# A change to a kernel

A Trainium2 kernel in raw Bass for eight cores. Each change is traced through the code before it is run; then its result is given, and at the end why.

## The inputs

From the reference program:

~~~python
D_MODEL = 1024
BATCH = 8
SEQ = 2048
DEPTH = 4
DEC_BATCH = 128
DEC_SEQ = 4
PAST_LEN = 16384
PAGE_SIZE = 128
N_MIXERS = 2
N_CONV = (DEPTH + 1) // 2
N_POOL = DEPTH // 2
CONV_W = 3
POOL_WINDOWS = (2, 4, 8, 16)
N_POOL_GROUPS = len(POOL_WINDOWS)
POOL_GROUP = D_MODEL // N_POOL_GROUPS
POOL_HIST = max(POOL_WINDOWS) - 1
D_FF = 2816
N_NORMS = 6
EPS = 1e-6
kernel_name = "macaron_conv_pool_hybrid_step"
def setup_inputs(seed: int = 0) -> dict:
    key = jax.random.key(seed)
    ks = jax.random.split(key, 14)
    f32 = jnp.float32
    nrm = lambda k, shape, sc: jax.random.normal(k, shape, f32) * sc
    return {
        "x_prompt": nrm(ks[0], (BATCH, SEQ, D_MODEL), 1.0),
        "x_sample": nrm(ks[1], (DEC_BATCH, DEC_SEQ, D_MODEL), 1.0),
        "state_conv": nrm(ks[2], (N_CONV, DEC_BATCH, CONV_W - 1, D_MODEL), 1.0),
        "state_pool": nrm(ks[3], (N_POOL, DEC_BATCH, POOL_HIST, D_MODEL), 1.0),
        "norm_gains": 1.0 + nrm(ks[4], (DEPTH, N_NORMS, D_MODEL), 0.1),
        "ffn_w_gate": nrm(ks[5], (DEPTH, 2, D_MODEL, D_FF), D_MODEL ** -0.5),
        "ffn_w_up": nrm(ks[6], (DEPTH, 2, D_MODEL, D_FF), D_MODEL ** -0.5),
        "ffn_w_down": nrm(ks[7], (DEPTH, 2, D_FF, D_MODEL), D_FF ** -0.5),
        "conv_w_in": nrm(ks[8], (N_CONV, D_MODEL, 3 * D_MODEL), D_MODEL ** -0.5),
        "conv_kernel": nrm(ks[9], (N_CONV, CONV_W, D_MODEL), CONV_W ** -0.5),
        "conv_w_out": nrm(ks[10], (N_CONV, D_MODEL, D_MODEL), D_MODEL ** -0.5),
        "pool_w_group": nrm(ks[11], (N_POOL, N_POOL_GROUPS, POOL_GROUP, POOL_GROUP), POOL_GROUP ** -0.5),
        "pool_scale": 1.0 + nrm(ks[12], (N_POOL, D_MODEL), 0.1),
    }
~~~

## The kernel

This version passes the check below. Parts that the changes do not touch are left out, as marked.

~~~python
import collections
import numpy as np
import concourse.bass as bass
import concourse.mybir as mybir
from concourse.bass_utils import run_bass_kernel_spmd
F32 = mybir.dt.float32
BF16 = mybir.dt.bfloat16
AF = mybir.ActivationFunctionType
ALU = mybir.AluOpType
D = 1024
DFF = 2816
NCH = 8
NFC = 22
SEQ = 2048
# ... lines 15 to 36 stand in the diff
        self.eng = {}
        for name in ("pe", "act", "dve", "pool", "sp"):
            self.eng[name] = dict(sem=nc.alloc_semaphore("s_" + name), count=0, waited={}, ops=[])
        self.lastw = {}
# ... lines 41 to 46 left out
        self.table = "silu"
# ... lines 48 to 58 left out
    def op(self, eng, fn, reads=(), writes=(), cost=500.0, dma_sem=None, final=False, table=None):
        e = self.eng[eng]
        deps = {}
        def add(tok):
            if tok is None:
                return
            k = tok[0].num
            if k not in deps or deps[k][1] < tok[1]:
                deps[k] = tok
# ... lines 68 to 74 left out
        for k, (sem, val) in deps.items():
            if eng == "pe" and sem is e["sem"]:
# ... lines 77 to 110 left out
    def emit(self):
        nc = self.nc
        finals = list(self.final_tokens.values())
        class FirstWait:
# ... lines 115 to 117 left out
            def __getattr__(self, name):
# ... lines 119 to 121 left out
                def g(*a, **k):
                    ins = attr(*a, **k)
                    if self._pend is not None and hasattr(ins, "_wait_ge"):
                        s_, v_ = self._pend
                        self._pend = None
                        ins._wait_ge(s_, v_)
                    return ins
                return g
        def replay(name, h):
            px = FirstWait(h)
            for waits, fn, inc in self.eng[name]["ops"]:
# ... lines 133 to 159 left out
    def op(self, eng, fn, reads=(), writes=(), **kw):
        self.items.append(("ops", [(eng, fn, list(reads), list(writes), kw)]))
# ... lines 162 to 169 left out
class Sched:
# ... lines 171 to 173 left out
        self.P = P
        self.chains = []
        self.done = set()
# ... lines 177 to 179 left out
    def step(self, ch, forced):
        P = self.P
        kind, what = ch.items[0]
# ... lines 183 to 189 left out
        else:
            if not forced:
                eng, fn, reads, writes, kw = what[0]
# ... lines 193 to 201 left out
    def pump(self):
        for ch in self.chains:
            while ch.items and self.step(ch, False):
                pass
        self.chains = [c for c in self.chains if c.items]
    def force(self):
        for ch in self.chains:
            if not ch.items:
                continue
            kind, what = ch.items[0]
# ... lines 212 to 218 left out
    def require(self, marker):
        self.pump()
        while marker not in self.done:
            self.force()
# ... lines 223 to 226 left out
def build_program():
    nc = bass.Bass("TRN2", target_bir_lowering=False)
    P = Prog(nc)
    S = Sched(P)
# ... lines 231 to 235 left out
    params_d = nc.dram_tensor("params", [128, 256], F32, kind="ExternalInput").ap()
    y_o = nc.dram_tensor("y_o", [NT, 128, TW], F32, kind="ExternalOutput").ap()
    cs_p = nc.dram_tensor("cs_p", [2, 128, NCH * 2], F32, kind="ExternalOutput").ap()
    cs_s = nc.dram_tensor("cs_s", [2, 128, NCH * NSQ * 2], F32, kind="ExternalOutput").ap()
    ps_p = nc.dram_tensor("ps_p", [2, 128, NCH * HIST], F32, kind="ExternalOutput").ap()
    ps_n = nc.dram_tensor("ps_n", [2, 128, NCH * NSM], F32, kind="ExternalOutput").ap()
# ... lines 242 to 250 stand in the diff
    sa = nc.alloc_sbuf_tensor("sa", [128, 2, TS], F32)
    rs = nc.alloc_sbuf_tensor("rs", [128, NXS, TS], F32)
    params = nc.alloc_sbuf_tensor("params_sb", [128, 256], F32)
    ones_bf = nc.alloc_sbuf_tensor("ones_bf", [128, 128], BF16)
    epst = nc.alloc_sbuf_tensor("epst", [128, 2], F32)
    ZW = 2 + NPL + NSQ * 6
    zfw = nc.alloc_sbuf_tensor("zf", [128, 2 * ZW], F32)
    zf = [zfw[:, i * ZW:(i + 1) * ZW] for i in range(2)]
    tb = nc.alloc_sbuf_tensor("tb", [128, 2, TS], F32)
    zc = nc.alloc_sbuf_tensor("zc", [128, NCH, 2], F32)
    chist = nc.alloc_sbuf_tensor("chist", [128, NCH, NSQ * 2], F32)
    poolh = nc.alloc_sbuf_tensor("poolh", [128, NCH, HIST], F32)
    pw = nc.alloc_sbuf_tensor("pw", [128, 2048], BF16)
    samp = nc.alloc_sbuf_tensor("samp", [128, NCH * NSM], F32)
    psamp = samp[:, :].rearrange("p (c k) -> p c k", c=NCH)
    csamp = samp[:, 0:NCH * NSQ * 2].rearrange("p (c k) -> p c k", c=NCH)
    invc = nc.alloc_sbuf_tensor("invc", [128, 4, 16], F32)
    tmpf = nc.alloc_sbuf_tensor("tmpf", [128, 2, 16], F32)
    psa = [nc.alloc_psum_tensor(f"psa{i}", [128, 512], F32) for i in range(4)]
    pso = [nc.alloc_psum_tensor(f"pso{i}", [128, 512], F32) for i in range(3)]
    pss = nc.alloc_psum_tensor("pss", [128, 512], F32)
    ring_sem = [P.dma_sem(f"ring{i}") for i in range(RING)]
    xl_sem = [P.dma_sem(f"xl{i}") for i in range(NXS)]
    xst_sem = [P.dma_sem(f"xst{i}") for i in range(NXS)]
    us_sem = [P.dma_sem(f"us{i}") for i in range(2)]
    misc_sem = P.dma_sem("misc")
    chist_sem = P.dma_sem("chist")
    csp_sem = P.dma_sem("csp")
    css_sem = P.dma_sem("css")
# ... lines 280 to 282 left out
    pw_sem = P.dma_sem("pw")
    cnt = {"psa": 0, "pso": 0, "q": 0, "chain": 0}
    def next_psa():
        i = cnt["psa"] % 4
        cnt["psa"] += 1
        return i
    def next_pso():
        i = cnt["pso"] % 3
        cnt["pso"] += 1
        return i
    SUBS = []
    for l in range(N_LAYERS):
# ... lines 295 to 303 stand in the diff
    b_ = 0
    for si, (kind, l, s_) in enumerate(SUBS):
        wbase.append(b_)
# ... lines 307 to 313 stand in the diff
    ws = {"issued": 0, "rel": set(), "ptr": 0}
    def issue_slots(upto):
        while ws["issued"] < min(upto, len(order)):
            i = ws["issued"]
            s = i % RING
            P.op("pool", lambda g, s=s, i=i: g.dma_start(out=ring[:, s, :], in_=wstream[order[i]]),
                 writes=[("slot", s)], dma_sem=ring_sem[s], cost=9000.0)
            ws["issued"] += 1
    def release(idxs):
        ws["rel"].update(idxs)
        while ws["ptr"] in ws["rel"]:
# ... lines 325 to 331 stand in the diff
            S.require(("accfree", acc_n["freed"]))
        return acc_free.popleft()
    def acc_give(a):
        acc_free.append(a)
        S.done.add(("accfree", acc_n["freed"]))
        acc_n["freed"] += 1
    def akeys(a, lo=0, hi=TW):
        return [("acc", a, c) for c in range(lo // TS, (hi - 1) // TS + 1)]
    def hkeys(t, cs=range(NCH)):
        return [("h", c, t) for c in cs]
    def xkeys(s, cs=range(NCH)):
        return [("xs", s, c) for c in cs]
    def gcol(l, n, c):
        return (l * 6 + n) * 8 + c
    def v4(ap):
# ... lines 347 to 352 stand in the diff
    P.op("dve", lambda v: v.memset(epst[:, 1:2], 4.0 * EPS), writes=[("eps",)], cost=100.0)
    for g in range(4):
        w = 2 << g
        P.op("dve", lambda v, g=g, w=w: v.memset(invc[:, g, :], 1.0 / w), writes=[("invc", g)], cost=100.0)
        for i in range(min(w - 1, HIST)):
            P.op("dve", lambda v, g=g, i=i: v.memset(invc[:, g, i:i + 1], 1.0 / (i + 1)), writes=[("invc", g)], cost=100.0)
# ... lines 359 to 406 stand in the diff
        W = HIST + npr
        UW = 2 * W
# ... lines 409 to 415 stand in the diff
        aw = lambda lo, hi: [("accof", t, c) for c in range(lo // TS, (hi - 1) // TS + 1)]
        uk = lambda i: ("pu", t, i)
        ak = ("pa", t)
        hk = lambda i: ("phs", t, i)
        zk = [("zf", 0), ("zf", 1)]
# ... lines 421 to 424 left out
        if smp:
            for g in range(2):
                ch.op("sp", lambda h, g=g: h.dma_start(out=acf(H[g], 2 * SW), in_=spool[j, :, g * 2 * SW:(g + 1) * 2 * SW]),
                      writes=[hk(g)] + aw(H[g], H[g] + 2 * SW), dma_sem=us_sem[g], cost=3000.0)
        def windows(src, srck, dst2, tot, w, wn):
            sh = 1
            i = 0
            while sh < w:
                dst, dk = dst2[i % 2]
# ... lines 434 to 440 stand in the diff
            return src, srck
        for g in range(4):
            w = 2 << g
# ... lines 444 to 446 left out
            uks = [uk(ui if not smp else 0)]
            ch.op("pool", lambda g_, u=u, g=g: g_.tensor_copy(out=u()[:, :, 0:HIST], in_=poolh[:, 2 * g:2 * g + 2, :]),
                  reads=[("poolh", g)], writes=uks + first, cost=260.0)
            for i in range(2):
                c = 2 * g + i
                gc_ = gcol(l, 2, c)
# ... lines 453 to 474 stand in the diff
                          reads=wk + [("invc", g)], writes=[("tmpf", i)], cost=120.0)
                    ch.op("dve", lambda v, u=u, g=g, i=i: v.tensor_tensor(out=hT[:, t, 2 * g + i, 0:HIST], in0=tmpf[:, i, 0:HIST], in1=u()[:, i, HIST:2 * HIST], op=ALU.subtract),
                          reads=[("tmpf", i)] + uks, writes=[("h", 2 * g + i, t)], cost=120.0)
            if smp:
                hb = g % 2
                us = lambda hb=hb: pair(H[hb], SW)
                usk = [hk(hb)]
                us4 = lambda hb=hb, i=0: acf(H[hb] + i * SW, SW).rearrange("p (s k) -> p s k", k=19)
                for i in range(2):
# ... lines 484 to 490 stand in the diff
                          reads=usk, writes=[("samp",)], cost=260.0)
                As = lambda: pair(A0, SW)
                Bs = lambda: zfl(2 * SW, SW)
                wins, wsk = windows(us, usk, [(As, [ak]), (Bs, zk)], SW, w, 2)
# ... lines 495 to 501 stand in the diff
                    g2 = g + 2
                    ch.op("sp", lambda h, g2=g2, hb=hb: h.dma_start(out=acf(H[hb], 2 * SW), in_=spool[j, :, g2 * 2 * SW:(g2 + 1) * 2 * SW]),
                          writes=usk, dma_sem=us_sem[hb], cost=3000.0)
        ch.mark(("winend", si, t))
        wsk_all = [uk(0), uk(1), ak, hk(0), hk(1)]
        for dc in range(NCH):
            g, dsub = dc // 2, dc % 2
            box = {}
# ... lines 510 to 516 stand in the diff
            ch.items.append(("pool_out", (box, fp, g, dc, sc, t, a_of, wsk_all)))
        if smp:
            ch.op("sp", lambda h: h.dma_start(out=ps_n[j], in_=samp[:, :]),
                  reads=[("samp",)], dma_sem=psn_sem, final=True, cost=3000.0)
            ch.op("sp", lambda h: h.dma_start(out=ps_p[j], in_=poolh[:].rearrange("p c k -> p (c k)")),
                  reads=[("poolh", g) for g in range(4)], dma_sem=psp_sem, final=True, cost=3000.0)
# ... lines 523 to 527 left out
    def start_of(ch):
        kind, what = ch.items[0]
        if kind != "ops":
            return 0.0
        eng, fn, reads, writes, kw = what[0]
        return max(P.ready(resolve(reads), resolve(writes)), P.free[eng]) - S.AHEAD[eng]
    S.start_of = start_of
    step0 = S.step
    def step(ch, forced):
        kind, what = ch.items[0]
        if kind == "pool_out":
            box, fp, g, dc, sc, t, a_of, wsk_all = what
            io = cnt["pso"] % 3
            reads = hkeys(t, (2 * g, 2 * g + 1)) + [("pw",)]
            if not forced:
# ... lines 543 to 552 stand in the diff
            ch.items[0] = ("ops", [(e_, f_, resolve(r_), resolve(w_), k_) for e_, f_, r_, w_, k_ in what])
            ok = step0(ch, forced)
            if not ok:
                ch.items[0] = ("ops", what)
            return ok
        return step0(ch, forced)
    S.step = step
# ... lines 560 to 565 stand in the diff
        if k >= NXS:
            ch.need(("chain", k - NXS))
        src = x_in if si <= 0 else xd
        ch.op("sp", lambda h: h.dma_start(out=xs[:, s, :, :], in_=src[t].rearrange("p (c k) -> p c k", c=NCH)),
              reads=[("xd", t)] if si > 0 else [], writes=xkeys(s), dma_sem=xl_sem[s], cost=8000.0)
        hold = {}
        def a_of():
            return hold["a"]
        def take():
            hold["a"] = amap[t]
        if si >= 0:
            ch.need(("fin", si, t))
            ch.call(take)
            nxt = SUBS[si + 1] if si + 1 < len(SUBS) else None
            to_pool = nxt is not None and nxt[0] == "pool"
# ... lines 581 to 587 stand in the diff
                si += 1
                nxt = SUBS[si + 1]
            def give():
                acc_give(amap[t])
# ... lines 592 to 594 left out
            ch.op("sp", lambda h: h.dma_start(out=dst[t].rearrange("p (c k) -> p c k", c=NCH), in_=xs[:, s, :, :]),
                  reads=xkeys(s), writes=[("xd", t)], dma_sem=xst_sem[s], final=nxt is None, cost=8000.0)
# ... lines 597 to 605 left out
    def run_outs(n):
        for _ in range(min(n, len(outs))):
            outs.popleft()()
            S.pump()
    def slot_ready(idx):
        while ws["issued"] <= idx:
            assert outs, ("slot not loaded", idx, ws)
            run_outs(1)
    def ffn(si, groups):
        kind, l, s_ = SUBS[si]
# ... lines 616 to 621 left out
        for k, ts in enumerate(sets_of[si]):
            units += [(base[si] + k * NFC, gi, t, t == ts[-1]) for gi in range(ng) for t in ts]
        if si + 1 < len(SUBS) and SUBS[si + 1][0] == "pool":
            P.op("pool", lambda g: g.dma_start(out=pw[:], in_=wstream[wbase[si + 1], :, 0:2048]), writes=[("pw",)], dma_sem=pw_sem, cost=8000.0)
        for t in range(NT):
            make_chain(si, t)
# ... lines 628 to 633 stand in the diff
                idx = b0 + gs[gi] + jj
                s = idx % RING
                slot_ready(idx)
# ... lines 637 to 675 stand in the diff
                        if gi == ng - 1:
                            S.done.add(("fin", si, t))
                outs.append(out)
# ... lines 679 to 791 stand in the diff
    issue_slots(RING)
    for j in range(2):
        P.op("sp", lambda h, j=j: h.dma_start(out=ps_old[j], in_=sold[j, :, 4:HIST, :]), dma_sem=h2h_sem, final=True, cost=3000.0)
    for si, (kind, l, s_) in enumerate(SUBS):
# ... lines 796 to 839 left out
def kernel(x_prompt, x_sample, state_conv, state_pool, norm_gains, ffn_w_gate, ffn_w_up, ffn_w_down,
# ... lines 841 to 843 left out
    ws = build_wstream(f(ffn_w_gate), f(ffn_w_up), f(ffn_w_down), f(conv_w_in), f(conv_w_out), f(pool_w_group))
    pr = build_params(f(norm_gains), f(conv_kernel), f(pool_scale))
    in_maps = []
# ... lines 847 to 853 stand in the diff
        in_maps.append({"x_in": xt, "sconv": np.ascontiguousarray(sc).reshape(2, 128, NCH * NSQ * 2),
                        "spool": sp.reshape(2, 128, NCH * SW),
                        "sold": np.ascontiguousarray(state_pool[:, b0:b0 + NSQ]), "wstream": ws, "params": pr})
# ... lines 857 to 862 left out
    y_sample = np.empty((128, 4, D), np.float32)
    ncp = np.empty((2, 8, 2, D), np.float32)
    ncs = np.empty((2, 128, 2, D), np.float32)
    npp = np.empty((2, 8, HIST, D), np.float32)
    nps = np.empty((2, 128, HIST, D), np.float32)
# ... lines 868 to 876 stand in the diff
        nps[:, b0:b0 + NSQ, 0:HIST - 4] = r["ps_old"]
        nps[:, b0:b0 + NSQ, HIST - 4:] = r["ps_n"].reshape(2, 128, NCH, NSQ, 4).transpose(0, 3, 4, 2, 1).reshape(2, NSQ, 4, D)
    return (y_prompt, y_sample, ncp, ncs, npp, nps)
~~~

## The check

Each version is built for the chip and then run in the instruction-level simulator with its race detector on. The run must end, and the outputs must be finite and agree with the reference within bounds. A version can fail by a data race, a semaphore race, a deadlock, NaN or inf, wrong values, a read of memory that it has not written, or a refusal by the build. The simulator fills memory that was never written with NaN and refuses most reads of bytes that still belong to an earlier tile. The race detector takes semaphore waits and drains, with what follows from them, as order. Queue order serves between TensorE's matmuls and transposes, except in the row-tile case below; on another engine it does not order a compute instruction's write after an earlier compute instruction's read, whatever the distance. It also counts as data races, when nothing orders them, two engines on one PSUM bank and 32-partition quadrant, reads included; two matmuls from different row tiles of one tiling mode into one bank and quadrant; and two Pool instructions in which different Q7 cores both read or both write the same 16 partitions, the cores being counted from each operand's start partition. A wait on an engine's compute instruction covers its earlier compute instructions. Most reads of SBUF or PSUM bytes last written under another tensor's name are refused, padding included.

## Change 1, to the kernel above

~~~diff
--- before.py
+++ after.py
@@ -15,22 +15,30 @@
 NSQ = 16
 NSM = NSQ * 4
 NTOK = SEQ + NSM
-TS = 352
-NT = 6
+TS = 424
+NT = 5
 LAST = NT - 1
 NPL = SEQ - LAST * TS
 HIST = 15
 SW = NSQ * 19
 RING = 8
 SLOTW = 3072
-NXS = 3
+NXS = 2
+NACC = 5
 EPS = 1e-6
 N_CORES = 8
 N_LAYERS = 4
 N_SLOTS = 4 * 44 + 2 * 11 + 2 * 1
 TW = NCH * TS
-MM_NS = 149.0
 TABLE_NS = 1283.0
+def mm_ns(w):
+    return 2.4 + w / 2.4
+def dve_ns(n):
+    return 160.0 + n / 0.96
+def act_ns(n):
+    return 172.0 + n / 1.2
+def pool_ns(n):
+    return 154.0 + 2.27 * n
 class Prog:
     def __init__(self, nc):
         self.nc = nc
@@ -242,9 +250,9 @@
     ps_old = nc.dram_tensor("ps_old", [2, NSQ, HIST - 4, D], F32, kind="ExternalOutput").ap()
     xd = nc.dram_tensor("xd", [NT, 128, TW], F32, kind="Internal").ap()
     hT = nc.alloc_sbuf_tensor("hT", [128, NT, NCH, TS], BF16)
-    acc = nc.alloc_sbuf_tensor("acc", [128, NT, TW], F32)
-    accb = acc.bitcast(BF16).reshape([128, NT, 2, NCH, TS])
-    acc4 = acc.reshape([128, NT, NCH, TS])
+    acc = nc.alloc_sbuf_tensor("acc", [128, NACC, TW], F32)
+    accb = acc.bitcast(BF16).reshape([128, NACC, 2, NCH, TS])
+    acc4 = acc.reshape([128, NACC, NCH, TS])
     xs = nc.alloc_sbuf_tensor("xs", [128, NXS, NCH, TS], F32)
     ring = nc.alloc_sbuf_tensor("ring", [128, RING, SLOTW], BF16)
     gt = nc.alloc_sbuf_tensor("gt", [128, 2, 4, TS], BF16)
@@ -295,9 +303,9 @@
         SUBS.append(("ffn", l, 0))
         SUBS.append(("conv" if l % 2 == 0 else "pool", l, 0))
         SUBS.append(("ffn", l, 1))
-    ALL = [tuple(range(NT))]
-    HALVES = [tuple(range(NT // 2)), tuple(range(NT // 2, NT))]
-    sets_of = [HALVES if l % 2 else ALL for kind, l, s_ in SUBS]
+    HALVES = [tuple(range((NT + 1) // 2)), tuple(range((NT + 1) // 2, NT))]
+    LATE = [tuple(range(NT // 2)), tuple(range(NT // 2, NT))]
+    sets_of = [LATE if l % 2 and s_ else HALVES for kind, l, s_ in SUBS]
     wbase = []
     base = []
     order = []
@@ -307,7 +315,7 @@
         base.append(len(order))
         n = {"ffn": NFC, "conv": 11, "pool": 1}[kind]
         if kind != "pool":
-            for _ in (sets_of[si] if kind == "ffn" else ALL):
+            for _ in HALVES:
                 order += range(b_, b_ + n)
         b_ += n
     assert b_ == N_SLOTS
@@ -325,7 +333,7 @@
             ws["rel"].discard(ws["ptr"])
             ws["ptr"] += 1
         issue_slots(ws["ptr"] + RING)
-    acc_free = collections.deque(range(NT))
+    acc_free = collections.deque(range(NACC))
     acc_n = {"freed": 0, "taken": 0}
     def acc_take():
         if not acc_free:
@@ -347,6 +355,8 @@
         return ap.rearrange("p (s k) -> p s k", k=4)
     def npr_of(t):
         return TS if t < LAST else NPL
+    def wid(t):
+        return TS if t < LAST else NPL + NSM
     P.op("sp", lambda h: h.dma_start(out=params[:], in_=params_d), writes=[("params",)], dma_sem=misc_sem, cost=3000.0)
     P.op("dve", lambda v: v.memset(ones_bf[:], 1.0), writes=[("ones",)], cost=100.0)
     P.op("dve", lambda v: v.memset(epst[:, 0:1], EPS), writes=[("eps",)], cost=100.0)
@@ -359,48 +369,52 @@
     issue_slots(1)
     amap = {}
     def ch_square(ch, src_fn, skeys_fn, t):
+        w = wid(t)
         for half in range(2):
             cs = range(half * 4, half * 4 + 4)
-            ch.op("act", lambda a, half=half: a.activation(out=hT[:, t, half * 4:half * 4 + 4, :], in_=src_fn(half), func=AF.Square),
-                  reads=skeys_fn(cs), writes=hkeys(t, cs), cost=1370.0)
+            ch.op("act", lambda a, half=half: a.activation(out=hT[:, t, half * 4:half * 4 + 4, 0:w], in_=src_fn(half), func=AF.Square),
+                  reads=skeys_fn(cs), writes=hkeys(t, cs), cost=act_ns(4 * w))
     def ch_stats(ch, t, s, half):
+        w = wid(t)
         def f(pe):
             for c in range(NCH):
-                mm = pe.matmul(pss[:, 0:TS], lhsT=ones_bf[:], rhs=hT[:, t, c, :], start=(c == 0), stop=(c == NCH - 1))
+                mm = pe.matmul(pss[:, 0:w], lhsT=ones_bf[:], rhs=hT[:, t, c, 0:w], start=(c == 0), stop=(c == NCH - 1))
             return mm
         sc = (4.0 if half else 1.0) / D
         ei = 1 if half else 0
         ch.group([
-            ("pe", f, hkeys(t) + [("ones",)], [("pss",)], dict(cost=8 * MM_NS)),
-            ("act", lambda a: a.activation(out=pss[:, 0:TS], in_=pss[:, 0:TS], func=AF.Ln, scale=sc, bias=epst[:, ei:ei + 1]),
-             [("pss",), ("eps",)], [("pss",)], dict(cost=530.0, table="lnexp")),
-            ("act", lambda a: a.activation(out=rs[:, s, :], in_=pss[:, 0:TS], func=AF.Exp, scale=-0.5),
-             [("pss",)], [("rs", s)], dict(cost=460.0, table="lnexp")),
+            ("pe", f, hkeys(t) + [("ones",)], [("pss",)], dict(cost=8 * mm_ns(w))),
+            ("act", lambda a: a.activation(out=pss[:, 0:w], in_=pss[:, 0:w], func=AF.Ln, scale=sc, bias=epst[:, ei:ei + 1]),
+             [("pss",), ("eps",)], [("pss",)], dict(cost=act_ns(w) + 65.0, table="lnexp")),
+            ("act", lambda a: a.activation(out=rs[:, s, 0:w], in_=pss[:, 0:w], func=AF.Exp, scale=-0.5),
+             [("pss",)], [("rs", s)], dict(cost=act_ns(w), table="lnexp")),
         ])
     def ch_post(ch, l, n, t, s, a_of, half, split):
-        ch_square(ch, lambda hf: acc4[:, a_of(), hf * 4:hf * 4 + 4, :], lambda cs: [("accof", t, c) for c in cs], t)
+        w = wid(t)
+        ch_square(ch, lambda hf: acc4[:, a_of(), hf * 4:hf * 4 + 4, 0:w], lambda cs: [("accof", t, c) for c in cs], t)
         ch_stats(ch, t, s, half)
         for hf in range(2):
             for c in range(hf * 4, hf * 4 + 4):
                 gc_ = gcol(l, n, c)
                 ch.op("dve", lambda v, c=c, gc_=gc_: v.scalar_tensor_tensor(
-                    out=acc4[:, a_of(), c, :], in0=acc4[:, a_of(), c, :], scalar=params[:, gc_:gc_ + 1], in1=rs[:, s, :],
+                    out=acc4[:, a_of(), c, 0:w], in0=acc4[:, a_of(), c, 0:w], scalar=params[:, gc_:gc_ + 1], in1=rs[:, s, 0:w],
                     op0=ALU.mult, op1=ALU.mult),
-                    reads=[("accof", t, c), ("rs", s), ("params",)], writes=[("accof", t, c)], cost=560.0)
+                    reads=[("accof", t, c), ("rs", s), ("params",)], writes=[("accof", t, c)], cost=dve_ns(w) + 40.0)
             cs = range(hf * 4, hf * 4 + 4)
             eng = "dve" if (split and hf == 1) else "pool"
             ch.op(eng, lambda g_, hf=hf: g_.tensor_tensor(
-                out=xs[:, s, hf * 4:hf * 4 + 4, :], in0=xs[:, s, hf * 4:hf * 4 + 4, :], in1=acc4[:, a_of(), hf * 4:hf * 4 + 4, :], op=ALU.add),
-                reads=xkeys(s, cs) + [("accof", t, c) for c in cs], writes=xkeys(s, cs), cost=1550.0 if eng == "dve" else 3100.0)
+                out=xs[:, s, hf * 4:hf * 4 + 4, 0:w], in0=xs[:, s, hf * 4:hf * 4 + 4, 0:w], in1=acc4[:, a_of(), hf * 4:hf * 4 + 4, 0:w], op=ALU.add),
+                reads=xkeys(s, cs) + [("accof", t, c) for c in cs], writes=xkeys(s, cs), cost=dve_ns(4 * w) if eng == "dve" else pool_ns(4 * w))
     def ch_pre(ch, l, n, t, s):
-        ch_square(ch, lambda hf: xs[:, s, hf * 4:hf * 4 + 4, :], lambda cs: xkeys(s, cs), t)
+        w = wid(t)
+        ch_square(ch, lambda hf: xs[:, s, hf * 4:hf * 4 + 4, 0:w], lambda cs: xkeys(s, cs), t)
         ch_stats(ch, t, s, False)
         for c in range(NCH):
             gc_ = gcol(l, n, c)
             ch.op("dve", lambda v, c=c, gc_=gc_: v.scalar_tensor_tensor(
-                out=hT[:, t, c, :], in0=xs[:, s, c, :], scalar=params[:, gc_:gc_ + 1], in1=rs[:, s, :],
+                out=hT[:, t, c, 0:w], in0=xs[:, s, c, 0:w], scalar=params[:, gc_:gc_ + 1], in1=rs[:, s, 0:w],
                 op0=ALU.mult, op1=ALU.mult),
-                reads=[("xs", s, c), ("rs", s), ("params",)], writes=[("h", c, t)], cost=560.0)
+                reads=[("xs", s, c), ("rs", s), ("params",)], writes=[("h", c, t)], cost=dve_ns(w) + 40.0)
     def ch_pool(ch, l, si, t, s, a_of):
         j = l // 2
         npr = npr_of(t)
@@ -409,7 +423,8 @@
         smp = t == LAST
         U = [0, UW] if not smp else [0, 0]
         A0 = 2 * UW if not smp else UW
-        H = [A0 + 2 * SW, A0 + 4 * SW]
+        AW = 2 * max(W, SW)
+        H = [A0 + AW, A0 + AW + 2 * SW]
         acf = lambda lo, n: acc[:, a_of(), lo:lo + n]
         pair = lambda lo, w_: acf(lo, 2 * w_).rearrange("p (i k) -> p i k", k=w_)
         zfl = lambda n, w_: zfw[:, 0:n].rearrange("p (i k) -> p i k", k=w_)
@@ -434,7 +449,7 @@
                 lo = 2 * sh - 1
                 ch.op("pool", lambda g_, dst=dst, src=src, lo=lo, sh=sh, tot=tot: g_.tensor_tensor(
                     out=dst()[:, :, lo:tot], in0=src()[:, :, lo:tot], in1=src()[:, :, lo - sh:tot - sh], op=ALU.add),
-                    reads=srck, writes=dk, cost=250.0 + 4.0 * tot)
+                    reads=srck, writes=dk, cost=pool_ns(2 * tot))
                 src, srck = dst, dk
                 sh *= 2
                 i += 1
@@ -453,22 +468,22 @@
                 ch.op("dve", lambda v, u=u, i=i, c=c, gc_=gc_, npr=npr: v.scalar_tensor_tensor(
                     out=u()[:, i, HIST:HIST + npr], in0=xs[:, s, c, 0:npr], scalar=params[:, gc_:gc_ + 1], in1=rs[:, s, 0:npr],
                     op0=ALU.mult, op1=ALU.mult),
-                    reads=[("xs", s, c), ("rs", s), ("params",)], writes=uks, cost=560.0)
+                    reads=[("xs", s, c), ("rs", s), ("params",)], writes=uks, cost=dve_ns(npr) + 40.0)
             ch.op("pool", lambda g_, u=u, g=g, npr=npr: g_.tensor_copy(out=poolh[:, 2 * g:2 * g + 2, :], in_=u()[:, :, npr:npr + HIST]),
                   reads=uks, writes=[("poolh", g)], cost=260.0)
-            firsta = aw(A0, A0 + 2 * (SW if smp else W)) if g == 0 else []
+            firsta = aw(A0, A0 + AW) if g == 0 else []
             A = lambda: pair(A0, W)
             B = lambda: zfl(UW, W)
             if g == 0:
                 ch.op("pool", lambda g_, A=A, u=u, W=W: g_.tensor_tensor(out=A()[:, :, 1:W], in0=u()[:, :, 1:W], in1=u()[:, :, 0:W - 1], op=ALU.add),
-                      reads=uks, writes=[ak] + firsta, cost=250.0 + 4.0 * W)
+                      reads=uks, writes=[ak] + firsta, cost=pool_ns(2 * W))
                 win, wk = A, [ak]
             else:
                 win, wk = windows(u, uks, [(A, [ak]), (B, zk)], W, w, 2)
             ch.op("dve", lambda v, win=win, u=u, g=g, w=w, npr=npr: v.scalar_tensor_tensor(
                 out=hT[:, t, 2 * g:2 * g + 2, 0:npr], in0=win()[:, :, HIST:HIST + npr], scalar=1.0 / w, in1=u()[:, :, HIST:HIST + npr],
                 op0=ALU.mult, op1=ALU.subtract),
-                reads=wk + uks, writes=hkeys(t, (2 * g, 2 * g + 1)), cost=120.0 + 2 * npr / 0.96)
+                reads=wk + uks, writes=hkeys(t, (2 * g, 2 * g + 1)), cost=dve_ns(2 * npr))
             if t == 0:
                 for i in range(2):
                     ch.op("dve", lambda v, win=win, g=g, i=i: v.tensor_tensor(out=tmpf[:, i, 0:HIST], in0=win()[:, i, HIST:2 * HIST], in1=invc[:, g, 0:HIST], op=ALU.mult),
@@ -484,7 +499,7 @@
                     c = 2 * g + i
                     gc_ = gcol(l, 2, c)
                     ch.op("dve", lambda v, us4=us4, i=i, c=c, gc_=gc_: v.scalar_tensor_tensor(
-                        out=us4(i=i)[:, :, HIST:19], in0=v4(xs[:, s, c, NPL:TS]), scalar=params[:, gc_:gc_ + 1], in1=v4(rs[:, s, NPL:TS]),
+                        out=us4(i=i)[:, :, HIST:19], in0=v4(xs[:, s, c, NPL:NPL + NSM]), scalar=params[:, gc_:gc_ + 1], in1=v4(rs[:, s, NPL:NPL + NSM]),
                         op0=ALU.mult, op1=ALU.mult),
                         reads=[("xs", s, c), ("rs", s), ("params",)] + usk, writes=usk, cost=250.0)
                     ch.op("act", lambda a, us4=us4, i=i, c=c: a.activation(out=v4(psamp[:, c, :]), in_=us4(i=i)[:, :, HIST:19], func=AF.Copy),
@@ -495,7 +510,7 @@
                 for i in range(2):
                     c = 2 * g + i
                     ch.op("dve", lambda v, wins=wins, us4=us4, i=i, c=c, w=w: v.scalar_tensor_tensor(
-                        out=v4(hT[:, t, c, NPL:TS]), in0=wins()[:, i, :].rearrange("p (s k) -> p s k", k=19)[:, :, HIST:19], scalar=1.0 / w,
+                        out=v4(hT[:, t, c, NPL:NPL + NSM]), in0=wins()[:, i, :].rearrange("p (s k) -> p s k", k=19)[:, :, HIST:19], scalar=1.0 / w,
                         in1=us4(i=i)[:, :, HIST:19], op0=ALU.mult, op1=ALU.subtract),
                         reads=wsk + usk, writes=[("h", c, t)], cost=250.0)
                 if g + 2 < 4:
@@ -510,7 +525,7 @@
             def fp(pe, g=g, dsub=dsub, box=box):
                 for cc in range(2):
                     o_ = (g * 2 + cc) * 256 + dsub * 128
-                    mm = pe.matmul(pso[box["io"]][:, 0:TS], lhsT=pw[:, o_:o_ + 128], rhs=hT[:, t, 2 * g + cc, :],
+                    mm = pe.matmul(pso[box["io"]][:, 0:wid(t)], lhsT=pw[:, o_:o_ + 128], rhs=hT[:, t, 2 * g + cc, 0:wid(t)],
                                    start=(cc == 0), stop=(cc == 1))
                 return mm
             sc = 240 + j * 8 + dc
@@ -543,10 +558,10 @@
                 if P.ready(reads, [("pso", io)]) > S.now() - 300.0 or P.free["act"] > S.now() + 900.0:
                     return False
             box["io"] = next_pso()
-            P.op("pe", fp, reads=reads, writes=[("pso", io)], cost=2 * MM_NS)
+            P.op("pe", fp, reads=reads, writes=[("pso", io)], cost=2 * mm_ns(wid(t)))
             a = a_of()
-            P.op("act", lambda e, io=io, dc=dc, sc=sc, a=a: e.activation(out=acc4[:, a, dc, :], in_=pso[io][:, 0:TS], func=AF.Copy, scale=params[:, sc:sc + 1]),
-                 reads=[("pso", io), ("params",)], writes=[("acc", a, dc)] + wsk_all, cost=560.0)
+            P.op("act", lambda e, io=io, dc=dc, sc=sc, a=a: e.activation(out=acc4[:, a, dc, 0:wid(t)], in_=pso[io][:, 0:wid(t)], func=AF.Copy, scale=params[:, sc:sc + 1]),
+                 reads=[("pso", io), ("params",)], writes=[("acc", a, dc)] + wsk_all, cost=act_ns(wid(t)) + 30.0)
             ch.items.popleft()
             return True
         if kind == "ops":
@@ -560,6 +575,7 @@
     def make_chain(si, t):
         kind, l, s_ = SUBS[si] if si >= 0 else (None, 0, 0)
         ch = Chain()
+        w = wid(t)
         k = cnt["chain"]
         cnt["chain"] += 1
         s = k % NXS
@@ -581,7 +597,7 @@
             n = 3 if kind == "conv" else (1 if s_ == 0 else 5)
             ch_post(ch, l, n, t, s, a_of, kind == "ffn", not to_pool)
             if to_pool:
-                ch_square(ch, lambda hf: xs[:, s, hf * 4:hf * 4 + 4, :], lambda cs: xkeys(s, cs), t)
+                ch_square(ch, lambda hf: xs[:, s, hf * 4:hf * 4 + 4, 0:w], lambda cs: xkeys(s, cs), t)
                 ch_stats(ch, t, s, False)
                 ch_pool(ch, l, si + 1, t, s, a_of)
                 ch_post(ch, l, 3, t, s, a_of, False, False)
@@ -628,6 +644,7 @@
         for ui, (b0, gi, t, closes) in enumerate(units):
             u = ui % 2
             G = groups[gi]
+            w = wid(t)
             if gi == 0:
                 S.require(("h", si, t))
             for jj in range(G):
@@ -637,39 +654,39 @@
                 q = cnt["q"] % 2
                 cnt["q"] += 1
                 ia, ib = next_psa(), next_psa()
-                def fa(pe, s, i, off, t=t):
+                def fa(pe, s, i, off, t=t, w=w):
                     for k in range(NCH):
-                        mm = pe.matmul(psa[i][:, 0:TS], lhsT=ring[:, s, off + k * 128:off + (k + 1) * 128],
-                                       rhs=hT[:, t, k, :], start=(k == 0), stop=(k == NCH - 1))
+                        mm = pe.matmul(psa[i][:, 0:w], lhsT=ring[:, s, off + k * 128:off + (k + 1) * 128],
+                                       rhs=hT[:, t, k, 0:w], start=(k == 0), stop=(k == NCH - 1))
                     return mm
-                P.op("pe", lambda pe, fa=fa, s=s, ia=ia: fa(pe, s, ia, 0), reads=hkeys(t) + [("slot", s)], writes=[("psa", ia)], cost=8 * MM_NS)
-                P.op("pe", lambda pe, fa=fa, s=s, ib=ib: fa(pe, s, ib, 1024), reads=hkeys(t) + [("slot", s)], writes=[("psa", ib)], cost=8 * MM_NS)
-                P.op("act", lambda a, ia=ia, q=q: a.activation(out=sa[:, q, :], in_=psa[ia][:, 0:TS], func=AF.Silu),
-                     reads=[("psa", ia)], writes=[("sa", q)], cost=465.0, table="silu")
-                P.op("dve", lambda v, ib=ib, q=q, u=u, jj=jj: v.tensor_tensor(
-                    out=gt[:, u, jj, :], in0=psa[ib][:, 0:TS], in1=sa[:, q, :], op=ALU.mult),
-                    reads=[("psa", ib), ("sa", q)], writes=[("g", u, jj)], cost=525.0)
+                P.op("pe", lambda pe, fa=fa, s=s, ia=ia: fa(pe, s, ia, 0), reads=hkeys(t) + [("slot", s)], writes=[("psa", ia)], cost=8 * mm_ns(w))
+                P.op("pe", lambda pe, fa=fa, s=s, ib=ib: fa(pe, s, ib, 1024), reads=hkeys(t) + [("slot", s)], writes=[("psa", ib)], cost=8 * mm_ns(w))
+                P.op("act", lambda a, ia=ia, q=q, w=w: a.activation(out=sa[:, q, 0:w], in_=psa[ia][:, 0:w], func=AF.Silu),
+                     reads=[("psa", ia)], writes=[("sa", q)], cost=act_ns(w), table="silu")
+                P.op("dve", lambda v, ib=ib, q=q, u=u, jj=jj, w=w: v.tensor_tensor(
+                    out=gt[:, u, jj, 0:w], in0=psa[ib][:, 0:w], in1=sa[:, q, 0:w], op=ALU.mult),
+                    reads=[("psa", ib), ("sa", q)], writes=[("g", u, jj)], cost=dve_ns(w))
                 S.pump()
                 run_outs(-(-len(outs) // (G - jj)))
             slots = [(b0 + gs[gi] + jj) % RING for jj in range(G)]
             for c in range(NCH):
-                def out(c=c, gi=gi, t=t, u=u, G=G, slots=slots, b0=b0, closes=closes):
+                def out(c=c, gi=gi, t=t, u=u, G=G, slots=slots, b0=b0, closes=closes, w=w):
                     if gi == 0 and c == 0:
                         amap[t] = acc_take()
                     a = amap[t]
                     io = next_pso()
                     def fo(pe):
                         for jj in range(G):
-                            mm = pe.matmul(pso[io][:, 0:TS], lhsT=ring[:, slots[jj], 2048 + c * 128:2048 + (c + 1) * 128],
-                                           rhs=gt[:, u, jj, :], start=(jj == 0), stop=(jj == G - 1))
+                            mm = pe.matmul(pso[io][:, 0:w], lhsT=ring[:, slots[jj], 2048 + c * 128:2048 + (c + 1) * 128],
+                                           rhs=gt[:, u, jj, 0:w], start=(jj == 0), stop=(jj == G - 1))
                         return mm
-                    P.op("pe", fo, reads=[("g", u, jj) for jj in range(G)] + [("slot", s) for s in slots], writes=[("pso", io)], cost=G * MM_NS)
+                    P.op("pe", fo, reads=[("g", u, jj) for jj in range(G)] + [("slot", s) for s in slots], writes=[("pso", io)], cost=G * mm_ns(w))
                     if gi == 0:
-                        P.op("act", lambda e: e.activation(out=acc4[:, a, c, :], in_=pso[io][:, 0:TS], func=AF.Copy),
-                             reads=[("pso", io)], writes=[("acc", a, c)], cost=465.0)
+                        P.op("act", lambda e: e.activation(out=acc4[:, a, c, 0:w], in_=pso[io][:, 0:w], func=AF.Copy),
+                             reads=[("pso", io)], writes=[("acc", a, c)], cost=act_ns(w))
                     else:
-                        P.op("dve", lambda v: v.tensor_tensor(out=acc4[:, a, c, :], in0=pso[io][:, 0:TS], in1=acc4[:, a, c, :], op=ALU.add),
-                             reads=[("pso", io), ("acc", a, c)], writes=[("acc", a, c)], cost=525.0)
+                        P.op("dve", lambda v: v.tensor_tensor(out=acc4[:, a, c, 0:w], in0=pso[io][:, 0:w], in1=acc4[:, a, c, 0:w], op=ALU.add),
+                             reads=[("pso", io), ("acc", a, c)], writes=[("acc", a, c)], cost=dve_ns(w))
                     if c == NCH - 1:
                         if closes:
                             release(range(b0 + gs[gi], b0 + gs[gi + 1]))
@@ -679,113 +696,112 @@
     def conv(si):
         kind, l, s_ = SUBS[si]
         j = l // 2
-        b0 = base[si]
         for t in range(NT):
             make_chain(si, t)
         kcol = lambda k, c: 192 + (j * 3 + k) * 8 + c
         P.op("sp", lambda h: h.dma_start(out=chist[:].rearrange("p c k -> p (c k)"), in_=sconv[j]), writes=[("chist",)], dma_sem=chist_sem, cost=3000.0)
         P.op("dve", lambda v: v.memset(zc[:], 0.0), writes=[("zc", c) for c in range(NCH)], cost=100.0)
-        bslot = {}
-        PFX = 3
-        order = [(c, t) for t in range(NT) for c in range(PFX)]
-        order += [(c, t) for c in range(PFX, NCH) for t in range(NT)]
-        seen = set()
-        def b2(c, t):
-            return accb[:, bslot[t // 2], t % 2, c, :]
-        def b2key(c, t):
-            return ("acc", bslot[t // 2], (t % 2) * 4 + c // 2)
-        for n_, (c, t) in enumerate(order):
-            if t not in seen:
-                seen.add(t)
-                S.require(("h", si, t))
-                if t % 2 == 0:
-                    bslot[t // 2] = acc_take()
-            slot_ready(b0 + c)
-            s = (b0 + c) % RING
-            zi = n_ % 2
-            z = zf[zi]
-            npr = npr_of(t)
-            smp = t == LAST
-            zs = z[:, 2 + NPL:ZW].rearrange("p (s k) -> p s k", k=6)
-            if not smp:
-                z = zfw[:, zi * ZW:zi * ZW + 2 + TS]
-            zk = ("zf", zi)
-            P.op("pool", lambda g_, z=z, c=c: g_.tensor_copy(out=z[:, 0:2], in_=zc[:, c, :]), reads=[("zc", c)], writes=[zk], cost=240.0)
+        zn = 0
+        for hi, ts in enumerate(HALVES):
+            b0 = base[si] + hi * 11
+            bslot = {}
+            def b2(c, t):
+                return accb[:, bslot[t], (t - ts[0]) % 2, c, 0:wid(t)]
+            def b2key(c, t):
+                return ("acc", bslot[t], ((t - ts[0]) % 2) * 4 + c // 2)
+            for c in range(NCH):
+                for t in ts:
+                    if c == 0:
+                        S.require(("h", si, t))
+                        bslot[t] = bslot[t - 1] if (t - ts[0]) % 2 else acc_take()
+                    slot_ready(b0 + c)
+                    conv_step(j, c, t, (b0 + c) % RING, zn % 2, b2(c, t), b2key(c, t), kcol)
+                    zn += 1
+                    if t == ts[-1]:
+                        release([b0 + c])
+                    S.pump()
+                    run_outs(2)
+            if hi == 1:
+                P.op("sp", lambda h: h.dma_start(out=cs_s[j], in_=samp[:, 0:NCH * NSQ * 2]), reads=[("samp",)], dma_sem=css_sem, final=True, cost=3000.0)
+                P.op("sp", lambda h: h.dma_start(out=cs_p[j], in_=zc[:].rearrange("p c k -> p (c k)")), reads=[("zc", c) for c in range(NCH)], dma_sem=csp_sem, final=True, cost=3000.0)
+            slot_ready(b0 + 10)
+            wslots = [(b0 + 8 + i) % RING for i in range(3)]
+            for t in ts:
+                w = wid(t)
+                amap[t] = acc_take()
+                a = amap[t]
+                for dc in range(NCH):
+                    io = next_pso()
+                    def fw(pe, dc=dc, io=io, w=w, bs=[b2(cc, t) for cc in range(NCH)], wslots=wslots):
+                        for cc in range(NCH):
+                            mm = pe.matmul(pso[io][:, 0:w], lhsT=ring[:, wslots[cc // 3], (cc % 3) * 1024 + dc * 128:(cc % 3) * 1024 + (dc + 1) * 128],
+                                           rhs=bs[cc], start=(cc == 0), stop=(cc == NCH - 1))
+                        return mm
+                    P.op("pe", fw, reads=[b2key(cc, t) for cc in range(NCH)] + [("slot", s_) for s_ in wslots], writes=[("pso", io)], cost=8 * mm_ns(w))
+                    P.op("act", lambda e, dc=dc, io=io, a=a, w=w: e.activation(out=acc4[:, a, dc, 0:w], in_=pso[io][:, 0:w], func=AF.Copy),
+                         reads=[("pso", io)], writes=[("acc", a, dc)], cost=act_ns(w))
+                    S.pump()
+                S.done.add(("fin", si, t))
+                if t == ts[-1] or (t - ts[0]) % 2:
+                    acc_give(bslot[t])
+                if t == ts[-1]:
+                    release(range(b0 + 8, b0 + 11))
+                S.pump()
+    def conv_step(j, c, t, s, zi, bb, bk, kcol):
+        w = wid(t)
+        npr = npr_of(t)
+        smp = t == LAST
+        z = zf[zi]
+        zs = z[:, 2 + NPL:ZW].rearrange("p (s k) -> p s k", k=6)
+        if not smp:
+            z = zfw[:, zi * ZW:zi * ZW + 2 + TS]
+        zk = ("zf", zi)
+        tk = ("tb", zi)
+        P.op("pool", lambda g_: g_.tensor_copy(out=z[:, 0:2], in_=zc[:, c, :]), reads=[("zc", c)], writes=[zk], cost=240.0)
+        if smp:
+            P.op("pool", lambda g_: g_.tensor_copy(out=zs[:, :, 0:2], in_=chist[:, c, :].rearrange("p (s k) -> p s k", k=2)),
+                 reads=[("chist",)], writes=[zk], cost=240.0)
+        io = next_pso()
+        ic, iv = next_psa(), next_psa()
+        for bank, bkey, off in ((psa[ic], ("psa", ic), 1024), (psa[iv], ("psa", iv), 2048), (pso[io], ("pso", io), 0)):
+            def fm(pe, bank=bank, off=off):
+                for k in range(NCH):
+                    mm = pe.matmul(bank[:, 0:w], lhsT=ring[:, s, off + k * 128:off + (k + 1) * 128], rhs=hT[:, t, k, 0:w],
+                                   start=(k == 0), stop=(k == NCH - 1))
+                return mm
+            P.op("pe", fm, reads=hkeys(t) + [("slot", s)], writes=[bkey], cost=8 * mm_ns(w))
+        q = cnt["q"] % 2
+        cnt["q"] += 1
+        P.op("act", lambda a: a.activation(out=sa[:, q, 0:w], in_=psa[ic][:, 0:w], func=AF.Copy),
+             reads=[("psa", ic)], writes=[("sa", q)], cost=act_ns(w))
+        P.op("dve", lambda v: v.tensor_tensor(out=z[:, 2:2 + npr], in0=psa[iv][:, 0:npr], in1=sa[:, q, 0:npr], op=ALU.mult),
+             reads=[("psa", iv), ("sa", q)], writes=[zk], cost=dve_ns(npr))
+        if smp:
+            P.op("dve", lambda v: v.tensor_tensor(
+                out=zs[:, :, 2:6], in0=v4(psa[iv][:, NPL:w]), in1=v4(sa[:, q, NPL:w]), op=ALU.mult),
+                reads=[("psa", iv), ("sa", q)], writes=[zk], cost=200.0)
+        k0, k1, k2 = kcol(0, c), kcol(1, c), kcol(2, c)
+        P.op("act", lambda a: a.activation(out=tb[:, zi, 0:npr], in_=z[:, 0:npr], func=AF.Copy, scale=params[:, k0:k0 + 1]),
+             reads=[zk, ("params",)], writes=[tk], cost=act_ns(npr) + 60.0)
+        if smp:
+            P.op("act", lambda a: a.activation(out=v4(tb[:, zi, NPL:w]), in_=zs[:, :, 0:4], func=AF.Copy, scale=params[:, k0:k0 + 1]),
+                 reads=[zk, ("params",)], writes=[tk], cost=330.0)
+        P.op("pool", lambda g_: g_.tensor_copy(out=zc[:, c, :], in_=z[:, npr:npr + 2]), reads=[zk], writes=[("zc", c)], cost=240.0)
+        if smp:
+            P.op("pool", lambda g_: g_.tensor_copy(out=csamp[:, c, :].rearrange("p (s k) -> p s k", k=2), in_=zs[:, :, 4:6]),
+                 reads=[zk], writes=[("samp",)], cost=240.0)
+        for kk, off in ((k1, 1), (k2, 2)):
+            P.op("dve", lambda v, kk=kk, off=off: v.scalar_tensor_tensor(
+                out=tb[:, zi, 0:npr], in0=z[:, off:off + npr], scalar=params[:, kk:kk + 1], in1=tb[:, zi, 0:npr],
+                op0=ALU.mult, op1=ALU.add),
+                reads=[zk, tk, ("params",)], writes=[tk], cost=dve_ns(npr))
             if smp:
-                P.op("pool", lambda g_, zs=zs, c=c: g_.tensor_copy(out=zs[:, :, 0:2], in_=chist[:, c, :].rearrange("p (s k) -> p s k", k=2)),
-                     reads=[("chist",)], writes=[zk], cost=240.0)
-            io = next_pso()
-            ic, iv = next_psa(), next_psa()
-            for bank, bk, off in ((psa[ic], ("psa", ic), 1024), (psa[iv], ("psa", iv), 2048), (pso[io], ("pso", io), 0)):
-                def fm(pe, bank=bank, off=off, s=s, t=t):
-                    for k in range(NCH):
-                        mm = pe.matmul(bank[:, 0:TS], lhsT=ring[:, s, off + k * 128:off + (k + 1) * 128], rhs=hT[:, t, k, :],
-                                       start=(k == 0), stop=(k == NCH - 1))
-                    return mm
-                P.op("pe", fm, reads=hkeys(t) + [("slot", s)], writes=[bk], cost=8 * MM_NS)
-            q = cnt["q"] % 2
-            cnt["q"] += 1
-            P.op("act", lambda a, q=q, ic=ic: a.activation(out=sa[:, q, :], in_=psa[ic][:, 0:TS], func=AF.Copy),
-                 reads=[("psa", ic)], writes=[("sa", q)], cost=465.0)
-            P.op("dve", lambda v, z=z, q=q, iv=iv, npr=npr: v.tensor_tensor(
-                out=z[:, 2:2 + npr], in0=psa[iv][:, 0:npr], in1=sa[:, q, 0:npr], op=ALU.mult),
-                reads=[("psa", iv), ("sa", q)], writes=[zk], cost=525.0)
-            if smp:
-                P.op("dve", lambda v, zs=zs, q=q, iv=iv: v.tensor_tensor(
-                    out=zs[:, :, 2:6], in0=v4(psa[iv][:, NPL:TS]), in1=v4(sa[:, q, NPL:TS]), op=ALU.mult),
-                    reads=[("psa", iv), ("sa", q)], writes=[zk], cost=200.0)
-            k0, k1, k2 = kcol(0, c), kcol(1, c), kcol(2, c)
-            tk = ("tb", zi)
-            P.op("act", lambda a, z=z, zi=zi, npr=npr, k0=k0: a.activation(out=tb[:, zi, 0:npr], in_=z[:, 0:npr], func=AF.Copy, scale=params[:, k0:k0 + 1]),
-                 reads=[zk, ("params",)], writes=[tk], cost=560.0)
-            if smp:
-                P.op("act", lambda a, zs=zs, zi=zi, k0=k0: a.activation(out=v4(tb[:, zi, NPL:TS]), in_=zs[:, :, 0:4], func=AF.Copy, scale=params[:, k0:k0 + 1]),
-                     reads=[zk, ("params",)], writes=[tk], cost=330.0)
-            P.op("pool", lambda g_, z=z, c=c, npr=npr: g_.tensor_copy(out=zc[:, c, :], in_=z[:, npr:npr + 2]), reads=[zk], writes=[("zc", c)], cost=240.0)
-            if smp:
-                P.op("pool", lambda g_, zs=zs, c=c: g_.tensor_copy(out=csamp[:, c, :].rearrange("p (s k) -> p s k", k=2), in_=zs[:, :, 4:6]),
-                     reads=[zk], writes=[("samp",)], cost=240.0)
-            for kk, off in ((k1, 1), (k2, 2)):
-                P.op("dve", lambda v, z=z, zi=zi, npr=npr, kk=kk, off=off: v.scalar_tensor_tensor(
-                    out=tb[:, zi, 0:npr], in0=z[:, off:off + npr], scalar=params[:, kk:kk + 1], in1=tb[:, zi, 0:npr],
+                P.op("dve", lambda v, kk=kk, off=off: v.scalar_tensor_tensor(
+                    out=v4(tb[:, zi, NPL:w]), in0=zs[:, :, off:off + 4], scalar=params[:, kk:kk + 1], in1=v4(tb[:, zi, NPL:w]),
                     op0=ALU.mult, op1=ALU.add),
-                    reads=[zk, tk, ("params",)], writes=[tk], cost=520.0)
-                if smp:
-                    P.op("dve", lambda v, zs=zs, zi=zi, kk=kk, off=off: v.scalar_tensor_tensor(
-                        out=v4(tb[:, zi, NPL:TS]), in0=zs[:, :, off:off + 4], scalar=params[:, kk:kk + 1], in1=v4(tb[:, zi, NPL:TS]),
-                        op0=ALU.mult, op1=ALU.add),
-                        reads=[zk, tk, ("params",)], writes=[tk], cost=200.0)
-            bb = b2(c, t)
-            P.op("dve", lambda v, bb=bb, io=io, zi=zi: v.tensor_tensor(out=bb, in0=pso[io][:, 0:TS], in1=tb[:, zi, :], op=ALU.mult),
-                 reads=[("pso", io), tk], writes=[b2key(c, t)], cost=525.0)
-            if t == LAST:
-                release([b0 + c])
-            S.pump()
-            run_outs(2)
-        P.op("sp", lambda h: h.dma_start(out=cs_s[j], in_=samp[:, 0:NCH * NSQ * 2]), reads=[("samp",)], dma_sem=css_sem, final=True, cost=3000.0)
-        P.op("sp", lambda h: h.dma_start(out=cs_p[j], in_=zc[:].rearrange("p c k -> p (c k)")), reads=[("zc", c) for c in range(NCH)], dma_sem=csp_sem, final=True, cost=3000.0)
-        slot_ready(b0 + 10)
-        wslots = [(b0 + 8 + i) % RING for i in range(3)]
-        for t in range(NT):
-            amap[t] = acc_take()
-            a = amap[t]
-            for dc in range(NCH):
-                io = next_pso()
-                def fw(pe, dc=dc, io=io, t=t):
-                    for cc in range(NCH):
-                        mm = pe.matmul(pso[io][:, 0:TS], lhsT=ring[:, wslots[cc // 3], (cc % 3) * 1024 + dc * 128:(cc % 3) * 1024 + (dc + 1) * 128],
-                                       rhs=b2(cc, t), start=(cc == 0), stop=(cc == NCH - 1))
-                    return mm
-                P.op("pe", fw, reads=[b2key(cc, t) for cc in range(NCH)] + [("slot", s_) for s_ in wslots], writes=[("pso", io)], cost=8 * MM_NS)
-                P.op("act", lambda e, dc=dc, io=io, a=a: e.activation(out=acc4[:, a, dc, :], in_=pso[io][:, 0:TS], func=AF.Copy),
-                     reads=[("pso", io)], writes=[("acc", a, dc)], cost=465.0)
-                S.pump()
-            S.done.add(("fin", si, t))
-            if t % 2 == 1:
-                acc_give(bslot[t // 2])
-            if t == LAST:
-                release(range(b0 + 8, b0 + 11))
-            S.pump()
+                    reads=[zk, tk, ("params",)], writes=[tk], cost=200.0)
+        P.op("dve", lambda v: v.tensor_tensor(out=bb, in0=pso[io][:, 0:w], in1=tb[:, zi, 0:w], op=ALU.mult),
+             reads=[("pso", io), tk], writes=[bk], cost=dve_ns(w))
     for t in range(NT):
         make_chain(-1, t)
     S.pump()
@@ -847,7 +863,9 @@
     for i in range(N_CORES):
         b0 = i * NSQ
         xc = np.concatenate([x_prompt[i], x_sample[b0:b0 + NSQ].reshape(NSM, D)], axis=0)
-        xt = np.ascontiguousarray(xc.reshape(NT, TS, NCH, 128).transpose(0, 3, 2, 1)).reshape(NT, 128, TW)
+        xp = np.zeros((NT * TS, D), np.float32)
+        xp[0:NTOK] = xc
+        xt = np.ascontiguousarray(xp.reshape(NT, TS, NCH, 128).transpose(0, 3, 2, 1)).reshape(NT, 128, TW)
         sc = state_conv[:, b0:b0 + NSQ].reshape(2, NSQ, 2, NCH, 128).transpose(0, 4, 3, 1, 2)
         sp = np.zeros((2, 128, NCH, NSQ, 19), np.float32)
         sp[..., 0:HIST] = state_pool[:, b0:b0 + NSQ].reshape(2, NSQ, HIST, NCH, 128).transpose(0, 4, 3, 1, 2)
@@ -868,9 +886,9 @@
     for i in range(N_CORES):
         r = R[i]
         b0 = i * NSQ
-        y = r["y_o"].reshape(NT, 128, NCH, TS).transpose(0, 3, 2, 1).reshape(NTOK, D)
+        y = r["y_o"].reshape(NT, 128, NCH, TS).transpose(0, 3, 2, 1).reshape(NT * TS, D)
         y_prompt[i] = y[0:SEQ]
-        y_sample[b0:b0 + NSQ] = y[SEQ:].reshape(NSQ, 4, D)
+        y_sample[b0:b0 + NSQ] = y[SEQ:NTOK].reshape(NSQ, 4, D)
         ncp[:, i] = r["cs_p"].reshape(2, 128, NCH, 2).transpose(0, 3, 2, 1).reshape(2, 2, D)
         ncs[:, b0:b0 + NSQ] = r["cs_s"].reshape(2, 128, NCH, NSQ, 2).transpose(0, 3, 4, 2, 1).reshape(2, NSQ, 2, D)
         npp[:, i] = r["ps_p"].reshape(2, 128, NCH, HIST).transpose(0, 3, 2, 1).reshape(2, HIST, D)
~~~

### Trace

1. The hunks in order.
 - Constants: TS 352→424, NT 6→5, NXS 3→2, new NACC=5; cost functions replace `MM_NS`.
 - `acc`, `accb`, `acc4`: first free dim becomes NACC.
 - `sets_of`: HALVES=(0,1,2),(3,4); LATE=(0,1),(2,3,4) for the second FFN of odd layers. Conv weights are now streamed twice.
 - `acc_free` holds NACC entries; `wid(t)` is 424, or NPL+NSM on the last tile.
 - Chain helpers, pool, FFN: operands cut to `0:w`; pool gets `AW`, so `H` moves.
 - `conv`: two passes over the tiles, body moved to `conv_step`, new `bslot` rule.
 - Host: input padded to NT*TS rows, output sliced to NTOK.

2. Shapes. NPL = 2048−4·424 = 352, NTOK = 2112, NT·TS = 2120, wid(4) = 416. A PSUM operand has at most 424 fp32, inside the 512 of a bank. ZW = 2+352+96 = 450. A conv z for a full tile is 2+424 = 426 ≤ 450, so the two halves of `zfw` do not overlap.

3. Space, in bytes per partition: hT 33920, acc 67840, xs 27136, ring 49152, gt 6784, sa 3392, rs 3392, params 1024, ones 256, epst 8, zf 3600, tb 3392, zc 64, chist 1024, poolh 480, pw 4096, samp 2048, invc 256, tmpf 128. The sum is 207992 against about 212992 usable (the Trainium skill's SBUF page gives 208 KiB after the descriptor scratch). By the same list the old version needs 212280. The new one is smaller, so space closes.

4. Are columns 416..423 of the last tile ever read unwritten? `xs` is loaded whole from `x_in`, whose padding is `np.zeros`, and stored whole. The residual add touches `0:w`, so the padding stays zero through `xd` and `y_o`. hT, acc4, gt, sa and rs are written and read at `0:w`. `tb` on the last tile is written at 0:352 and 352:416, then read at `0:w`. `b2` ends with `0:wid(t)` for writer and reader. In pool, hT gets `0:npr` and `NPL:NPL + NSM`, and `fp` reads `0:wid(t)`. Nothing unwritten is read.

5. Pool scratch. Full tile: W=439, UW=878, U=[0,878], A0=1756, AW=878, end 2634 ≤ TW=3392. `zfl(UW, W)` takes 878 of 900. Last tile: W=367, UW=734, A0=734, AW=2·max(367,304)=734, H=[1468,2076], end 2684. The old 2·SW=608 would have let A reach into H; `AW = 2 * max(W, SW)` closes that. `firsta=aw(A0, A0 + AW)` covers the larger region. The lines that form `first` are left out.

6. bf16 view: 3392 fp32 = 6784 bf16 = 2·8·424. Element (p,c) starts at (8p+c)·424 bf16, i.e. fp32 chunk 4p+c//2, which is exactly `b2key`. Half 0: t=0 takes a buffer (p=0), t=1 shares it (p=1), t=2 takes another (p=0). Half 1: t=3 takes, t=4 shares. Gives: `t == ts[-1] or (t - ts[0]) % 2` fires at t=1 and t=2, then only at t=4. Each buffer is given back once, after its last reader is queued; the next writer takes the key dependency.

7. Can `acc_take` starve with five buffers? On entry to conv, at worst tiles 3 and 4 of the preceding FFN hold two; bslot[0] and bslot[2] make four, amap[0] five. amap[1] then requires `accfree`, which forces the preceding tile-3 chain. Its `fin` needs the FFN's outs. Each unit drains earlier outs before its end, so only the 8 outs of the last unit can be left, and `run_outs(2)` over 24 conv steps runs them. In half 1: amap[0..2] plus bslot[3] make four, amap[3] five, and amap[4] forces chain (conv,0), whose `fin` is set and whose predecessor is tile 3 of the preceding sub, already required by `h`. An FFN in front of pool holds at most five, one per tile. After LATE, conv needs `h` of tile 2 at its third step; that tile's last outs ran inside the unit of tile 3. No circular wait appears.

8. Ring. `order` appends 11 entries per half, and `b0 = base[si] + hi * 11` matches. At c=7, index b0+7 needs the pointer at b0, which the earlier releases give. `slot_ready(b0 + 10)` comes after eight releases, so 16 are issued. Half 1 starts after `release(range(b0 + 8, b0 + 11))`. FFN strides by `k * NFC` over two sets, and `order` extends by HALVES; `sets_of[si]` and HALVES are both of length two. For two-tile sets, the closing outs of group g run inside the first unit of group g+1, before g+2 loads.

9. Closures. `bs=[b2(cc, t) ...]`, `wslots=wslots` and `w=w` are bound at definition, and `b2(c, t)` is evaluated before `conv_step` runs. Inside `conv_step` each call has its own scope; loop names are bound through `bank=bank, off=off` and `kk=kk, off=off`. The late replay therefore sees the right values. In FFN, `out` binds `w=w`.

10. Conv state. For each c the order is t=0,1,2, then 3,4, through `("zc", c)`; the memset precedes. `zi = zn % 2` alternates continuously under keys `zf` and `tb`. `cs_s` and `cs_p` are queued at hi==1 after all c. The three banks are two of `psa` and one of `pso`, keyed per bank; their readers carry the same keys, as a PSUM page of the Trainium skill asks for by bank.

11. NXS=2 with NT=5. Chain k loads `xd[t]`, which chain k−5 stores; `("chain", k - NXS)` reaches k−2, k−4, k−6. Formerly 6 was a multiple of 3, so the storing chain was always reached. Now the gate does not reach it directly. If the load were queued before that store, its read of `("xd", t)` would miss the dependency. For (si,0), the gate is (si−1,3): that chain must finish before (si−1,0) for a fault. Tile 0 gets `fin` a whole set earlier, sits earlier in `S.chains`, and `pump` and `force` visit in list order. For (si,1) the gate is tile 4 of si−1, whose last outs, where si−1 is an FFN, run only in the first units of si, after `require(("h", si, 0))`. For (si,2) the gate is (si,0), whose `fin` comes only with the last group of its set, or after a conv pass. For (conv,3) the gate is (conv,1) finished, which itself waits for (prev,4); tile 3 precedes 4, and the `accfree` forcing in half 0 takes it first. With pool, windows would follow tile order through `winend`, though the waiting line is left out. The margins are a full chain or more, so the inversion looks out of reach, though it is not closed by one line.

12. New operands: slices `0:w` keep unit inner step and start partition 0; no PSUM operand reaches Pool; each DVE instruction has at most one PSUM tensor. Host reshapes agree: 2120 rows in and out, sample rows 2048..2111.

13. Weighing: sizes, keys, buffers and ring indices agree. The riskiest new access is the `xd[t]` load under the two-slot gate of step 11, held by chain order and by `h` and `fin`; for unwritten columns, `0:w` and the zero padding close it. Wrong values through step 11 are the remaining doubt. The forecast is a pass.

Verdict before the run: it passes the check (chance of passing: 80 in 100).

### Result

The version passed the check. It also gave the right result on a Trainium2 chip.

## Why change 1 passed

A near version failed with a data race:

~~~text
RaceCondition: Single-core race (core 0)
WRITE(acc) without proper synchronization with prior op READ(acc) which is DVE instruction #1721, but this WRITE is only synchronized with DVE instructions through #1717.
[cut]
~~~

From that version to this one:

~~~diff
--- before.py
+++ after.py
@@ -424,5 +424,6 @@
         U = [0, UW] if not smp else [0, 0]
         A0 = 2 * UW if not smp else UW
-        H = [A0 + 2 * SW, A0 + 4 * SW]
+        AW = 2 * max(W, SW)
+        H = [A0 + AW, A0 + AW + 2 * SW]
         acf = lambda lo, n: acc[:, a_of(), lo:lo + n]
         pair = lambda lo, w_: acf(lo, 2 * w_).rearrange("p (i k) -> p i k", k=w_)
@@ -471,5 +472,5 @@
             ch.op("pool", lambda g_, u=u, g=g, npr=npr: g_.tensor_copy(out=poolh[:, 2 * g:2 * g + 2, :], in_=u()[:, :, npr:npr + HIST]),
                   reads=uks, writes=[("poolh", g)], cost=260.0)
-            firsta = aw(A0, A0 + 2 * (SW if smp else W)) if g == 0 else []
+            firsta = aw(A0, A0 + AW) if g == 0 else []
             A = lambda: pair(A0, W)
             B = lambda: zfl(UW, W)
~~~

The riskiest place is the pool scratch of the last tile, inside one `acc` buffer. There NPL = 352, W = 367 and SW = 304, so prompt windows `pair(A0, W)` occupy 734 to 1468.

The near version's `H = [A0 + 2 * SW, A0 + 4 * SW]` starts the first history at 1342, so 126 columns belong to both. They carry different keys, `ak` and `hk(0)`, and the code orders accesses by key. For g = 0 and g = 2 the DVE subtraction reads the windows from A, and the samples are then written into `us4`, in `H[0]`, under `usk` alone.

The message fits: a WRITE of `acc` ordered with DVE only through #1717 against a DVE read #1721. The pair is not named; likely it is that read and a DVE `us4` write, since the checker does not take queue order on DVE as ordering a write after an earlier read.

`AW = 2 * max(W, SW)` with `H = [A0 + AW, ...]` puts `H[0]` at 1468, where A ends. The first kernel had NPL = 288, so W = 303 was below SW = 304, and 2·SW held A. The deciding rule is in the code: dependencies follow keys, so regions with separate keys must not share bytes unless an operation that orders the two uses names both keys, as the writes with `firsta` and `wsk_all` do.

The trace in hindsight. Step 5 decided it: it computed W = 367, the end of A at 1468 and `H=[1468,2076]`, and named `AW` as what stops A from reaching H. It saw the overlap but did not say that it would be a race between keys. One sentence of step 7 is false: "After LATE, conv needs `h` of tile 2 at its third step". By `SUBS`, a LATE set belongs to the second FFN of an odd layer, which the next layer's first FFN or the end of the program follows, never conv; it is the third unit of that FFN that needs tile 2, so the slip did not change the verdict. Step 5 rested in part on the left-out lines that form `first`. Step 11 ended on margins, with the `winend` wait left out; the outputs agree with the reference, so that doubt is settled for this build only. The pass and the chip run also settle the buffer count of step 7 and the ring indices of step 8.

To carry over. When a tile size changes, recompute every hand-packed scratch region for the last tile as well, and check that a region sized by one quantity still holds the other that shares it, above all where the regions carry separate dependency keys.
